# First mixer's input modulation split into a token half and a context half, part of it moved to GpSimd, with filler matmuls around the first conditioning product

A Trainium2 kernel in raw Bass, reviewed for correctness before it was run.

## The reference

~~~python
import math
import jax, jax.numpy as jnp
from jax import lax
import numpy as np
D_MODEL = 1024
BATCH = 1
SEQ = 256
DEPTH = 2
GRID_W = 64
CTX_LEN = 256
MLA_HEADS = 8
QK_NOPE = 64
QK_ROPE = 32
V_DIM = 64
Q_LORA = 256
KV_LORA = 128
Q_BLOCK = 128
ROPE_BASE = 10000.0
ATTN_SCALE = (QK_NOPE + QK_ROPE) ** -0.5
ATTN_W = MLA_HEADS * V_DIM
POOL_WINDOWS = (2, 4, 8, 16)
POOL_GROUPS = 4
POOL_W = D_MODEL // 2
POOL_GC = POOL_W // POOL_GROUPS
IN_W = Q_LORA + KV_LORA + QK_ROPE + POOL_W
IN_SPLITS = (Q_LORA, Q_LORA + KV_LORA, Q_LORA + KV_LORA + QK_ROPE)
MIX_W = ATTN_W + POOL_W
FNET_GROUPS = 4
FNET_GC = D_MODEL // FNET_GROUPS
D_FF_DENSE = 2816
N_EXPERTS = 8
TOP_K = 2
D_FF_EXPERT = 3584
N_EVEN = (DEPTH + 1) // 2
N_ODD = DEPTH // 2
EPS = 1e-6
kernel_name = "hybrid_mla_pool_fnet_moe_prefix_dit"
def rmsnorm(x, g):
    x32 = x.astype(jnp.float32)
    y = x32 * lax.rsqrt(jnp.mean(x32 * x32, axis=-1, keepdims=True) + EPS)
    return (y * g.astype(jnp.float32)).astype(x.dtype)
def modulate(x, g, shift, scale):
    return rmsnorm(x, g) * (1.0 + scale) + shift
def axial_rope_tables(rows, dtype):
    row = jnp.repeat(jnp.arange(rows), GRID_W).astype(jnp.float32)
    col = jnp.tile(jnp.arange(GRID_W), rows).astype(jnp.float32)
    half = QK_ROPE // 2
    inv = 1.0 / (ROPE_BASE ** (jnp.arange(0, half, 2, dtype=jnp.float32) / half))
    ang_r = row[:, None] * inv[None, :]
    ang_c = col[:, None] * inv[None, :]
    return (jnp.cos(ang_r).astype(dtype), jnp.sin(ang_r).astype(dtype),
            jnp.cos(ang_c).astype(dtype), jnp.sin(ang_c).astype(dtype))
def rotate(x, cos, sin):
    x1, x2 = jnp.split(x, 2, axis=-1)
    return jnp.concatenate([x1 * cos - x2 * sin, x1 * sin + x2 * cos], axis=-1)
def axial_rope(x, tabs):
    cos_r, sin_r, cos_c, sin_c = tabs
    xr, xc = jnp.split(x, 2, axis=-1)
    return jnp.concatenate([rotate(xr, cos_r, sin_r), rotate(xc, cos_c, sin_c)], axis=-1)
def mla_q(c_q, g_cq, w_uq):
    B, L, _ = c_q.shape
    q = (rmsnorm(c_q, g_cq) @ w_uq).reshape(B, L, MLA_HEADS, QK_NOPE + QK_ROPE)
    return q[..., :QK_NOPE], q[..., QK_NOPE:]
def mla_kv(c_kv, g_ckv, w_ukv):
    B, L, _ = c_kv.shape
    kv = (rmsnorm(c_kv, g_ckv) @ w_ukv).reshape(B, L, MLA_HEADS, QK_NOPE + V_DIM)
    return kv[..., :QK_NOPE], kv[..., QK_NOPE:]
def mla_attend(q_nope, q_rope, k_nope, k_rope, v):
    s = (jnp.einsum('bqhd,bkhd->bhqk', q_nope, k_nope)
         + jnp.einsum('bqhr,bkr->bhqk', q_rope, k_rope))
    p = jax.nn.softmax(s.astype(jnp.float32) * ATTN_SCALE, axis=-1).astype(v.dtype)
    return jnp.einsum('bhqk,bkhd->bqhd', p, v)
def mla_blocked(q_nope, q_rope, k_nope, k_rope, v):
    B, L, H, _ = q_nope.shape
    nb = L // Q_BLOCK
    def to_blocks(t):
        return jnp.moveaxis(t.reshape(B, nb, Q_BLOCK, *t.shape[2:]), 1, 0)
    out = lax.map(lambda qs: mla_attend(qs[0], qs[1], k_nope, k_rope, v),
                  (to_blocks(q_nope), to_blocks(q_rope)))
    return jnp.moveaxis(out, 0, 1).reshape(B, L, H * V_DIM)
def multiscale_pool(p, pool_w, pool_scale):
    B, L, _ = p.shape
    pg = p.reshape(B, L, POOL_GROUPS, POOL_GC)
    csum = jnp.cumsum(pg.astype(jnp.float32), axis=1)
    csum = jnp.concatenate([jnp.zeros_like(csum[:, :1]), csum], axis=1)
    t = jnp.arange(L)[:, None]
    w = jnp.array(POOL_WINDOWS)[None, :]
    lo = jnp.clip(t - w // 2, 0, L)
    hi = jnp.clip(t - w // 2 + w, 0, L)
    g = jnp.arange(POOL_GROUPS)[None, :]
    win_sum = csum[:, hi, g, :] - csum[:, lo, g, :]
    mean = win_sum / (hi - lo).astype(jnp.float32)[:, :, None]
    mixed = (mean - pg.astype(jnp.float32)).astype(p.dtype)
    y = jnp.einsum('blgc,gcd->blgd', mixed, pool_w).reshape(B, L, POOL_W)
    return y * pool_scale
def fourier_mix(h, w_out):
    B, L, D = h.shape
    hg = h.astype(jnp.float32).reshape(B, L, FNET_GROUPS, FNET_GC)
    f = jnp.fft.fft2(hg, axes=(1, 3), norm='ortho').real.astype(h.dtype)
    return f.reshape(B, L, D) @ w_out
def swiglu(h, w1, w3, w2):
    return (jax.nn.silu(h @ w1) * (h @ w3)) @ w2
def moe_swiglu(h, router_w, w1, w3, w2):
    logits = (h @ router_w).astype(jnp.float32)
    top_v, top_i = lax.top_k(logits, TOP_K)
    top_p = jax.nn.softmax(top_v, axis=-1)
    gates = jnp.sum(jax.nn.one_hot(top_i, N_EXPERTS, dtype=jnp.float32) * top_p[..., None],
                    axis=-2).astype(h.dtype)
    y = jnp.zeros_like(h)
    for e in range(N_EXPERTS):
        y = y + gates[..., e:e + 1] * swiglu(h, w1[e], w3[e], w2[e])
    return y
def setup_inputs(seed: int = 0) -> dict:
    key = jax.random.key(seed)
    ks = iter(jax.random.split(key, 32))
    D = D_MODEL
    HQ = MLA_HEADS * (QK_NOPE + QK_ROPE)
    HKV = MLA_HEADS * (QK_NOPE + V_DIM)
    def nrm(shape, scale):
        return jax.random.normal(next(ks), shape, jnp.float32) * scale
    return {
        "x": nrm((BATCH, SEQ, D), 1.0),
        "c": nrm((BATCH, D), 1.0),
        "ctx": nrm((BATCH, CTX_LEN, D), 1.0),
        "c_ctx": nrm((D,), 1.0),
        "ada_w": nrm((DEPTH, D, 6 * D), 0.5 * D ** -0.5),
        "ada_b": nrm((DEPTH, 6 * D), 0.02),
        "norm_mix_g": 1.0 + nrm((DEPTH, D), 0.02),
        "norm_ffn_g": 1.0 + nrm((DEPTH, D), 0.02),
        "mix_in_w": nrm((N_EVEN, D, IN_W), D ** -0.5),
        "cq_norm_g": 1.0 + nrm((N_EVEN, Q_LORA), 0.02),
        "ckv_norm_g": 1.0 + nrm((N_EVEN, KV_LORA), 0.02),
        "w_uq": nrm((N_EVEN, Q_LORA, HQ), Q_LORA ** -0.5),
        "w_ukv": nrm((N_EVEN, KV_LORA, HKV), KV_LORA ** -0.5),
        "pool_w": nrm((N_EVEN, POOL_GROUPS, POOL_GC, POOL_GC), POOL_GC ** -0.5),
        "pool_scale": 1.0 + nrm((N_EVEN, POOL_W), 0.02),
        "mix_out_w": nrm((N_EVEN, MIX_W, D), MIX_W ** -0.5),
        "ffn_w1": nrm((N_EVEN, D, D_FF_DENSE), D ** -0.5),
        "ffn_w3": nrm((N_EVEN, D, D_FF_DENSE), D ** -0.5),
        "ffn_w2": nrm((N_EVEN, D_FF_DENSE, D), D_FF_DENSE ** -0.5),
        "fnet_out_w": nrm((N_ODD, D, D), D ** -0.5),
        "router_w": nrm((N_ODD, D, N_EXPERTS), D ** -0.5),
        "moe_w1": nrm((N_ODD, N_EXPERTS, D, D_FF_EXPERT), D ** -0.5),
        "moe_w3": nrm((N_ODD, N_EXPERTS, D, D_FF_EXPERT), D ** -0.5),
        "moe_w2": nrm((N_ODD, N_EXPERTS, D_FF_EXPERT, D), D_FF_EXPERT ** -0.5),
        "final_g": 1.0 + nrm((D,), 0.02),
    }
def reference(x, c, ctx, c_ctx, ada_w, ada_b, norm_mix_g, norm_ffn_g, mix_in_w, cq_norm_g,
              ckv_norm_g, w_uq, w_ukv, pool_w, pool_scale, mix_out_w, ffn_w1, ffn_w3, ffn_w2,
              fnet_out_w, router_w, moe_w1, moe_w3, moe_w2, final_g):
    B, L, D = x.shape
    Lc = ctx.shape[1]
    ROWS = L // GRID_W
    tabs = axial_rope_tables(ROWS, x.dtype)
    tabs_q = tuple(t[:, None, :] for t in tabs)
    s_lat = jax.nn.silu(c)
    s_ctx = jax.nn.silu(c_ctx)[None, :]
    for i in range(DEPTH):
        sh1, sc1, g1, sh2, sc2, g2 = jnp.split((s_lat @ ada_w[i] + ada_b[i])[:, None, :], 6, axis=-1)
        cs1, cc1, cg1, cs2, cc2, cg2 = jnp.split((s_ctx @ ada_w[i] + ada_b[i])[:, None, :], 6, axis=-1)
        ctx_needed = any(j % 2 == 0 for j in range(i + 1, DEPTH))
        h = modulate(x, norm_mix_g[i], sh1, sc1)
        if i % 2 == 0:
            e = i // 2
            hc = modulate(ctx, norm_mix_g[i], cs1, cc1)
            cq_c, ckv_c, kr_c, pool_c = jnp.split(hc @ mix_in_w[e], IN_SPLITS, axis=-1)
            kn_c, v_c = mla_kv(ckv_c, ckv_norm_g[e], w_ukv[e])
            cq_l, ckv_l, kr_l, pool_l = jnp.split(h @ mix_in_w[e], IN_SPLITS, axis=-1)
            qn_l, qr_l = mla_q(cq_l, cq_norm_g[e], w_uq[e])
            kn_l, v_l = mla_kv(ckv_l, ckv_norm_g[e], w_ukv[e])
            qr_l = axial_rope(qr_l, tabs_q)
            kr_l = axial_rope(kr_l, tabs)
            attn_l = mla_blocked(qn_l, qr_l,
                                 jnp.concatenate([kn_l, kn_c], axis=1),
                                 jnp.concatenate([kr_l, kr_c], axis=1),
                                 jnp.concatenate([v_l, v_c], axis=1))
            pool_out_l = multiscale_pool(pool_l, pool_w[e], pool_scale[e])
            mix_l = jnp.concatenate([attn_l, pool_out_l], axis=-1) @ mix_out_w[e]
            if ctx_needed:
                qn_c, qr_c = mla_q(cq_c, cq_norm_g[e], w_uq[e])
                attn_c = mla_attend(qn_c, qr_c, kn_c, kr_c, v_c).reshape(B, Lc, ATTN_W)
                pool_out_c = multiscale_pool(pool_c, pool_w[e], pool_scale[e])
                mix_c = jnp.concatenate([attn_c, pool_out_c], axis=-1) @ mix_out_w[e]
        else:
            o = i // 2
            mix_l = fourier_mix(h, fnet_out_w[o])
            if ctx_needed:
                hc = modulate(ctx, norm_mix_g[i], cs1, cc1)
                mix_c = fourier_mix(hc, fnet_out_w[o])
        x = x + g1 * mix_l
        h = modulate(x, norm_ffn_g[i], sh2, sc2)
        if i % 2 == 0:
            x = x + g2 * swiglu(h, ffn_w1[i // 2], ffn_w3[i // 2], ffn_w2[i // 2])
        else:
            x = x + g2 * moe_swiglu(h, router_w[i // 2], moe_w1[i // 2], moe_w3[i // 2], moe_w2[i // 2])
        if ctx_needed:
            ctx = ctx + cg1 * mix_c
            hc = modulate(ctx, norm_ffn_g[i], cs2, cc2)
            if i % 2 == 0:
                ctx = ctx + cg2 * swiglu(hc, ffn_w1[i // 2], ffn_w3[i // 2], ffn_w2[i // 2])
            else:
                ctx = ctx + cg2 * moe_swiglu(hc, router_w[i // 2], moe_w1[i // 2], moe_w3[i // 2], moe_w2[i // 2])
    return rmsnorm(x, final_g)
_drawn_inputs = setup_inputs
def setup_inputs(seed=0):
    import zlib
    import numpy as np
    out = dict(_drawn_inputs(seed))
    spreads = {}
    factors = {'ctx': 4.238,
     'norm_mix_g': 6.921,
     'norm_ffn_g': 4.216,
     'cq_norm_g': 8.0,
     'ckv_norm_g': 8.0,
     'pool_scale': 6.458,
     'final_g': 2.851}
    for name, (base, spread) in spreads.items():
        noise = np.random.default_rng([zlib.crc32(name.encode()), seed]).standard_normal(out[name].shape)
        drawn = base * np.exp(spread * noise) if base else spread * noise
        out[name] = __import__('jax').numpy.asarray(drawn.astype(out[name].dtype))
    for name, factor in factors.items():
        out[name] = (out[name] * factor).astype(out[name].dtype)
    return out
~~~

## The kernel before

This version passed the check below.

Parts that the change does not touch are left out, as marked.

~~~python
import math
from contextlib import ExitStack
import numpy as np
import concourse.bass as bass
from concourse import mybir
F32 = mybir.dt.float32
F32R = mybir.dt.float32r
I32 = mybir.dt.int32
ALU = mybir.AluOpType
ACT = mybir.ActivationFunctionType
AX_X = mybir.AxisListType.X
P = 128
D = 1024
KD = D // P
T = 256
TC = 256
TA = T + TC
GRID_W = 64
HEADS, NOPE, ROPE, VD = 8, 64, 32, 64
QK = NOPE + ROPE
Q_LORA, KV_LORA = 256, 128
WINDOWS = (2, 4, 8, 16)
NG = 4
GC = D // NG
HALF_GC = GC // 2 + 1
F_DENSE, F_EXPERT, EXPERTS = 2816, 3584, 8
PAIR = 2 * P
GROUPS = F_DENSE // PAIR
BLOCK = 4 * P
BLOCKS = F_EXPERT // BLOCK
SCALE = float(QK) ** -0.5
EPS = 1e-6
CAP = 96
QUAD = 32
TRIPLES = CAP // QUAD
GROUP = 4
MAX_ROUNDS = -(-T // CAP)
TABLE = EXPERTS * (MAX_ROUNDS + 1)
UNIT = KD * 512
UNIT_SLOTS = 3
PIECE = 2048
RING = 14 * PIECE
FOURS = 4
STEPS = 12
PHASES = 4
SCRATCH = UNIT_SLOTS * UNIT
ADA_UNITS = 6 * D // 512
PARTS = 3
SPLITS_DENSE = 2
MIXER_BUFFERS = {"mixin": 3, "mixout": 4, "fnet": 3}
PRODUCTS = ((0, 0), (0, 1), (1, 0))
PAD = 8
PADDED = T + 2 * PAD
VEC = {}
# ... lines 55 to 59 left out
VECS = _at
CON = {}
# ... lines 62 to 66 left out
CONS = _at
# ... lines 68 to 81 left out
DENSE = dense_pieces()
EXPERT = expert_pieces()
assert BLOCKS == 7
STEP_OF = {("up", 0, 0): 0, ("up", 0, 1): 1, ("down", 3): 2, ("up", 1, 0): 3, ("up", 1, 1): 4, ("down", 0): 5,
           ("up", 2, 0): 6, ("up", 2, 1): 7, ("down", 1): 8, ("up", 3, 0): 9, ("up", 3, 1): 10, ("down", 2): 11}
STEP_LAST = STEP_OF["down", 3]
STEP_PIECES = {0: (0, 4), 1: (4, 4), 2: (40, 2), 3: (8, 4), 4: (12, 4), 5: (16, 4),
               6: (20, 4), 7: (24, 4), 8: (28, 4), 9: (32, 2), 10: (34, 2), 11: (36, 4)}
Y_ROWS = ((1, 1, 2, 0), (0, 1, 2, 2))
DOWN = ((0, 1, 0, 0, True), (0, 0, 1, 1, True), (0, 0, 2, 2, True), (0, 0, 0, 3, True),
        (1, 1, 0, 0, False), (0, 1, 1, 1, True), (0, 1, 2, 2, True), (1, 0, 0, 3, False),
        (1, 0, 1, 0, True), (1, 1, 1, 1, False), (1, 0, 2, 2, False), (1, 1, 2, 3, True))
DOWN_ENDS = (1, 4, 6, 7, 8, 9, 10, 11)
DENSE_UNITS = -(-len(DENSE) // 2)
HALVES = 2 * 12
HALF_LAG = 2
def constants():
# ... lines 99 to 111 left out
    put("iota8", np.tile(np.arange(EXPERTS), (P, 1)))
    slots = np.concatenate([QUAD * g + np.arange(QUAD) for rows in Y_ROWS for g in rows])
    put("slot_of", np.tile(slots, (P, 1)))
    put("first_slot", np.tile(1.0 + CAP * np.arange(MAX_ROUNDS + 1), (P, 1)))
# ... lines 116 to 133 left out
    put("edge", np.tile(edge.reshape(1, -1), (P, 1)))
# ... lines 135 to 145 left out
def build(nc, vec_d, con_d, rope_d, x_d, ctx_d, ada_d, mixa_d, mixb_d, attn_d, mixout_d, ffn_d,
          dft_d, fnet_d, router_d, moe_d, out_d):
    ctx = ExitStack()
    with ctx:
        def sb(name, cols, dt=F32):
            return ctx.enter_context(nc.sbuf_tensor(name, [P, cols], dt))
        def sem(name):
            return ctx.enter_context(nc.semaphore(name))
# ... lines 154 to 173 left out
        bank = [ctx.enter_context(nc.psum_tensor(f"bank{b}", [P, 512], F32)) for b in range(8)]
# ... lines 175 to 192 left out
        values = view(ring, scratch + 4096, 4, HEADS * VD)
        probs = view(ring, scratch + 6144, 4, TA)
        ctxT = view(ring, scratch + 8192, KD, TC)
        queries = view(ring, scratch + 8192, HEADS, T)
        lora_sq = view(ring, scratch + 10240, 2, 512)
        rope_tmp = view(ring, scratch + 10240, 512)
        probsT = [view(t, at + n * 4 * T, 4, T) for t, at in ((ring, scratch + 10240), (tail, 768)) for n in range(2)]
        h_plain = view(ring, scratch, KD, TA)
        pool0 = view(ring, scratch + 12288, NG, PADDED)
        pool_w = view(ring, scratch + 13376, NG, P)
        pool1 = view(ring, scratch + 4096, NG, PADDED)
        pool2 = view(ring, scratch + 4096 + NG * PADDED, NG, PADDED)
        cqT = view(ring, scratch + 14336, 2, T)
        ckvT = view(ring, scratch + 14848, TA)
        krT = view(ring, scratch + 15360, TA)
        ada_rows = view(ring, scratch + 15872, 512)
        square_l = view(ring, scratch, KD, T)
# ... lines 210 to 232 left out
        hidden_parts = [view(split, 6 * PIECE + n * 2 * 2 * T, 2, 2, T) for n in range(2)]
        h_in = [view(split, n * 4096, KD, TA) for n in range(2)]
        mixed = [view(split, 8192 + n * KD * T, KD, T) for n in range(2)]
        assert 4 * 2 * GC <= 3 * TRIPLES * 2 * P and 8 * (T + 1) <= 3328
# ... lines 237 to 248 left out
        pool_in = sem("pool_in")
        attn_in, rope_in, router_in = sem("attn_in"), sem("rope_in"), sem("router_in")
        unit_in = [sem(f"unit_in{i}") for i in range(UNIT_SLOTS)]
        unit_free = [sem(f"unit_free{i}") for i in range(UNIT_SLOTS)]
        piece_in = [[sem(f"piece_in{four}_{at}") for at in range(4)] for four in range(FOURS)]
        scratch_free = sem("scratch_free")
        cond_ready = sem("cond_ready")
        rows_ready, rows_taken, ada_ready, ada_taken = (
            sem("rows_ready"), sem("rows_taken"), sem("ada_ready"), sem("ada_taken"))
        rows_zero = sem("rows_zero")
        h_high, h_low = sem("h_high"), sem("h_low")
        squared, mean_ready, root_ready = sem("squared"), sem("mean_ready"), sem("root_ready")
        token_ready, rstd_spread = sem("token_ready"), sem("rstd_spread")
        scaled, h_ready = sem("scaled"), sem("h_ready")
        rooted, context_scaled = sem("rooted"), sem("context_scaled")
        gain_ready, in_high, in_low, pool_high = sem("gain_ready"), sem("in_high"), sem("in_low"), sem("pool_high")
        pads_zero = sem("pads_zero")
        mixa_ready, mixa_taken = sem("mixa_ready"), sem("mixa_taken")
        cq_taken, kv_taken = sem("cq_taken"), sem("kv_taken")
        lora_squared, lora_mean, lora_root, lora_ready = (
            sem("lora_squared"), sem("lora_mean"), sem("lora_root"), sem("lora_ready"))
        prep_ready, prep_act, prep_dve = sem("prep_ready"), sem("prep_act"), sem("prep_dve")
        kr_roped, kr_spread, pooled = sem("kr_roped"), sem("kr_spread"), sem("pooled")
        scores_ready, max_ready, exp_ready, probs_ready = (
            sem("scores_ready"), sem("max_ready"), sem("exp_ready"), sem("probs_ready"))
        probsT_ready, probsT_taken = sem("probsT_ready"), sem("probsT_taken")
        pv_ready, pv_taken = sem("pv_ready"), sem("pv_taken")
        pool_ready, pool_taken = sem("pool_ready"), sem("pool_taken")
        proj_ready, residual = sem("proj_ready"), sem("residual")
        high_ready, low_ready, used, ffn_ready = sem("high_ready"), sem("low_ready"), sem("used"), sem("ffn_ready")
        gate_ready, hidden_ready, hidden_high, hidden_low = (
# ... lines 280 to 303 left out
        def add_ada(part):
            for u in range(4):
                add(f"ada{part}_{u}", ada_d[part // PARTS, 4 * (part % PARTS) + u], UNIT)
        add_ada(0)
        add("mixa", mixa_d, KD * 512)
# ... lines 309 to 329 left out
        FOUR_SLOTS = (8, 12, 0, 4)
# ... lines 331 to 340 left out
        EARLY = {first_unit["ffn8"]: ((1, 0),), first_unit["ffn10"]: ((3, 3),), first_unit["ffn16"]: ((4, 2), (4, 3)),
                 first_unit["fnet"] + 1: ((4, 1),)}
        HALVES_AFTER = {first_unit[f"ffn{n}"]: [h for h in (2 * n - 5, 2 * n - 4) if 0 <= h < HALVES] for n in range(2, DENSE_UNITS)}
        assert sum(len(hs) for hs in HALVES_AFTER.values()) == HALVES
        MIXER = {"mixin": [(first_unit[name], k, cols) for name, cols in (("mixa", 512), ("mixb", 416))
# ... lines 346 to 348 left out
        MIXER_AT = {"mixin": 8192, "mixout": 0, "fnet": 4096}
# ... lines 350 to 368 left out
        MIX_BANKS, FFN_BANKS, FNET_BANKS = (0, 1, 4, 5), (4, 5, 6, 7), (4, 5, 6, 7)
        CHAN_BANKS, ROW_BANKS = (4, 5, 6, 7), (2, 3, 0, 1)
        RUNS = [(part, (0, 1, 2, 3), 6, 7) for part in range(PARTS)]
        SUM_BANKS = (2, 3, 2)
        RUN_OF = {(part, u): n for n, (part, us, _, _) in enumerate(RUNS) for u in us}
        PREP = [("kr", 0)] + [("q", p) for p in range(4)] + [(kind, p) for p in range(4) for kind in ("rot", "k")] \
            + [("v", p) for p in range(4)]
        PREP_BY = ["act" if kind in ("q", "k", "v") else "dve" for kind, _ in PREP]
        NPREP = 6
# ... lines 378 to 380 left out
        TOK_ORDER, TOK_BANKS = (0, 2, 1, 3), (1, 3, 2, 0)
        ITEMS = [(hd, q) for hd in range(HEADS) for q in range(2)]
        ADA_ITEMS = {n: (2, (n - 1) // 2) for n in range(1, 8, 2)}
        ADA_TAKES = {2: 1.5, 8: 2, 10: 2.5}
        block = ctx.enter_context(nc.Block())
        @block.sync
        def _(sp):
# ... lines 388 to 468 left out
            sp.wait_ge(stored, 4 * 16)
        @block.gpsimd
        def _(pool):
            n_step = [0]
            def link(ins):
                n_step[0] += 1
                ins.then_inc(pool_step, 1)
                pool.wait_ge(pool_step, n_step[0])
            nc.gpsimd.memset(ada_rows, 0.0).then_inc(rows_zero, 1)
            nc.gpsimd.memset(condp[:, :], 0.0).then_inc(rows_zero, 1)
            nc.gpsimd.memset(pool0[:, :, 0:PAD], 0.0).then_inc(pads_zero, 1)
            nc.gpsimd.memset(pool0[:, :, PAD + T:], 0.0).then_inc(pads_zero, 1)
            pool.wait_ge(rooted, 1)
            pool.wait_ge(ctx_in, 16)
            for k in range(KD):
                nc.gpsimd.tensor_tensor(h_all[:, k, T:TA], ctxT[:, k, :], rstd[:, T:TA], ALU.mult).then_inc(context_scaled, 1)
            pool.wait_ge(pads_zero, 2)
            pool.wait_ge(rows_zero, 2)
            pool.wait_ge(mixa_taken, 2)
            pool.wait_ge(in_high, KD)
            pool.wait_ge(in_low, KD)
            pool.wait_ge(con_in, 16)
            n2, n4, n8, n16 = PADDED - 1, PADDED - 3, PADDED - 7, PADDED - 15
            link(nc.gpsimd.tensor_tensor(pool1[:, :, 0:n2], pool0[:, :, 0:n2], pool0[:, :, 1:1 + n2], ALU.add))
            link(nc.gpsimd.tensor_tensor(pool2[:, 1:, 0:n4], pool1[:, 1:, 0:n4], pool1[:, 1:, 2:2 + n4], ALU.add))
            link(nc.gpsimd.tensor_tensor(pool1[:, 2:, 0:n8], pool2[:, 2:, 0:n8], pool2[:, 2:, 4:4 + n8], ALU.add))
            link(nc.gpsimd.tensor_tensor(pool2[:, 3:, 0:n16], pool1[:, 3:, 0:n16], pool1[:, 3:, 8:8 + n16], ALU.add))
            for g, w in enumerate(WINDOWS):
                at = (pool1 if g % 2 == 0 else pool2)[:, g, PAD - w // 2:PAD - w // 2 + T]
                link(nc.gpsimd.tensor_scalar(at, at, 1.0 / w, None, ALU.mult))
                for n, ends in enumerate((at[:, 0:PAD], at[:, T - PAD:T])):
                    fix = C("edge")[:, (2 * g + n) * PAD:(2 * g + n + 1) * PAD]
                    link(nc.gpsimd.tensor_tensor(ends, ends, fix, ALU.mult))
                rows = pool0[:, g, PAD:PAD + T]
                nc.gpsimd.tensor_tensor(rows, at, rows, ALU.subtract).then_inc(pooled, 1)
        @block.scalar
        def _(act):
# ... lines 506 to 510 left out
            act.wait_ge(ctx_in, 16)
            nc.scalar.activation(square[:, :, T:TA], ctxT, ACT.Square).then_inc(squared, 1)
            act.wait_ge(con_in, 16)
            def mixer_highs(name, lo=0, hi=None):
                for m in range(first_piece[name] + lo, first_piece[name] + (len(MIXER[name]) if hi is None else hi)):
                    if m - first_piece[name] >= MIXER_BUFFERS[name]:
                        act.wait_ge(mixer_used, m - MIXER_BUFFERS[name] + 1)
                    unit_wait(act, mixer_pieces[m][0])
                    nc.scalar.activation(mixer_part(m, 0), mixer_source(m), ACT.Copy).then_inc(mixer_high, 1)
            def per_token(b):
                return bank[b][:, 0:2 * P].rearrange("p (a b) -> p a b", a=2)[:, :, 0]
            def root(stage, source, out):
                act.wait_ge(mean_ready, stage + 1)
                nc.scalar.activation(out, source, ACT.Sqrt, bias=C("eps")).then_inc(root_ready, 1)
            def shifts(done, target, halves):
                for k in range(KD):
                    for n, (lo, shift) in enumerate(halves):
                        act.wait_ge(scaled, done + k * len(halves) + n + 1)
                        nc.scalar.activation(target[:, k, lo:lo + T], target[:, k, lo:lo + T], ACT.Identity,
                                             bias=shift(k)).then_inc(h_ready, 1)
            def adac(layer, part, k, who=0):
                at = 96 * layer + 2 * (KD * part + k) + who
                return ada[:, at:at + 1]
            root(0, bank[0][:, :], rstd[:, :])
            act.wait_ge(scaled, KD)
            act.wait_ge(context_scaled, KD)
            act.wait_ge(gain_ready, 1)
            for k in range(KD):
                for n in range(2):
                    ins = nc.scalar.activation(h_in[0][:, k, n * T:(n + 1) * T], h_all[:, k, n * T:(n + 1) * T], ACT.Identity,
                                               bias=adac(0, 0, k, n), scale=moda[:, n * KD + k:n * KD + k + 1])
                ins.then_inc(in_high, 1)
                if k % 2:
                    mixer_highs("mixin", k // 2, k // 2 + 1)
            mixer_highs("mixin", 4, 7)
            act.wait_ge(pads_zero, 2)
            for n in range(2):
                if n:
                    act.wait_ge(mixer_used, 4)
                else:
                    act.wait_ge(mixa_ready, 1)
                nc.scalar.activation(pool0[:, 2 * n:2 * n + 2, PAD:PAD + T],
                                     bank[1 + n][:, :].rearrange("p (a b) -> p a b", a=2), ACT.Copy).then_inc(mixa_taken, 1)
            mixer_highs("mixin", 7)
            act.wait_ge(mixer_used, 8)
            nc.scalar.activation(lora_sq[:, 0, :], bank[3][:, :], ACT.Square).then_inc(lora_squared, 1)
            nc.scalar.activation(lora_sq[:, 1, :], bank[4][:, :], ACT.Square).then_inc(lora_squared, 1)
            act.wait_ge(lora_mean, 2)
            nc.scalar.activation(rstd[:, 0:T], bank[0][:, 0:T], ACT.Sqrt, bias=C("eps"),
                                 scale=float(D) / Q_LORA).then_inc(lora_root, 1)
            nc.scalar.activation(lora_sq[:, 1, :], bank[1][:, :], ACT.Sqrt, bias=C("eps"),
                                 scale=float(D) / KV_LORA).then_inc(lora_root, 1)
            for n, (kind, p) in enumerate(PREP):
                if PREP_BY[n] != "act":
                    continue
                act.wait_ge(prep_ready, n + 1)
                b = bank[n % NPREP]
                if kind == "q":
                    nc.scalar.activation(queries[0:QK, 2 * p:2 * p + 2, :],
                                         b[0:QK, :].rearrange("p (a b) -> p a b", a=2), ACT.Copy).then_inc(prep_act, 1)
                elif kind == "k":
                    nc.scalar.activation(keys[0:NOPE, 2 * p, :], b[0:NOPE, :], ACT.Copy)
                    nc.scalar.activation(keys[0:NOPE, 2 * p + 1, :], b[NOPE:P, :], ACT.Copy).then_inc(prep_act, 1)
# ... lines 574 to 589 left out
            for n in range(len(ITEMS)):
# ... lines 591 to 593 left out
                if n >= 4:
                    act.wait_ge(probsT_ready, n - 3)
                nc.scalar.activation(probs[:, n % 4, :], bank[n % 3][:, :], ACT.Exp, bias=small[:, 32 + n:33 + n],
                                     scale=SCALE, accum_out=small[:, 48 + n:49 + n]).then_inc(exp_ready, 1)
            for n in range(len(ITEMS) - 3, len(ITEMS)):
                turn_probs(n)
            mixer_highs("mixout", 0, MIXER_BUFFERS["mixout"])
            for g in range(NG):
                act.wait_ge(pool_ready, g // 2 + 1)
                nc.scalar.activation(mixed[0][:, NG + g, :], bank[3 + g // 2][:, (g % 2) * T:(g % 2) * T + T], ACT.Copy,
                                     scale=V("pool_scale")[:, g:g + 1]).then_inc(pool_high, 1)
            mixer_highs("mixout", MIXER_BUFFERS["mixout"])
            unit_wait(act, first_unit["ffn0"])
            act.wait_ge(mixer_used, first_piece["mixout"] + 5)
# ... lines 608 to 618 left out
            for k in range(KD):
                act.wait_ge(scaled, KD + k + 1)
                nc.scalar.activation(h_parts[:, 0, k, :], h[:, k, :], ACT.Identity, bias=adac(0, 3, k)).then_inc(h_high, 1)
            for q in range(1, len(DENSE)):
                if q % 2 == 0:
# ... lines 624 to 677 left out
            def take_y(i, step):
                act.wait_ge(e_used, STEPS * i + step)
                for n in range(2):
                    nc.scalar.activation(y_parts[0][:, n * 512:(n + 1) * 512], bank[3 + n][:, :], ACT.Copy,
                                         scale=slot_gate[:, n:n + 1]).then_inc(y_high[n], 1)
            def gates(i, phase, first):
                n = P if phase == 3 else 2 * P
# ... lines 685 to 713 left out
        def _(dve):
            n_step = [0]
            def link(ins):
                n_step[0] += 1
                ins.then_inc(dve_step, 1)
                dve.wait_ge(dve_step, n_step[0])
            def rest(source, parts):
                return nc.vector.tensor_tensor(parts[1], source, plain(parts[0]), ALU.subtract)
            def mixer_lows(name, lo=0, hi=None):
                for m in range(first_piece[name] + lo, first_piece[name] + (len(MIXER[name]) if hi is None else hi)):
                    dve.wait_ge(mixer_high, m + 1)
# ... lines 725 to 727 left out
                    if m + 1 == len(mixer_pieces) or mixer_pieces[m + 1][0] != u:
                        dve.wait_ge(mixer_low, m + 1)
                        dve.sem_inc(unit_free[unit_slot(u)], 1)
            def modulation(slot, name, lo, layer, part, who=0):
                at = 96 * layer + 2 * KD * part + who
                scale = ada[:, at:at + 2 * KD - who].rearrange("p (a b) -> p a b", b=2)[:, :, 0] if who == 0 else \
# ... lines 734 to 742 left out
            def take_ada(run):
# ... lines 744 to 747 left out
                for who in range(2):
                    out = ada[:, at:at + n].rearrange("p (a b) -> p a b", b=2)[:, :, who]
                    ins = nc.vector.tensor_tensor(out, turned[:, :, who], V("ada_b")[:, at // 2:(at + n) // 2], ALU.add)
                ins.then_inc(ada_taken, 1)
                dve.wait_ge(ada_taken, run + 1)
            def reciprocal(stage):
                dve.wait_ge(root_ready, stage + 1)
                nc.vector.reciprocal(token_root, token_root).then_inc(token_ready, 1)
                dve.wait_ge(rstd_spread, stage)
            def scale(source, target, slot, b):
                for k in range(KD):
                    nc.vector.scalar_tensor_tensor(out=target[:, k, :], in0=source[:, k, :],
                                                   scalar=moda[:, slot * KD + k:slot * KD + k + 1],
                                                   in1=bank[b][:, T:2 * T], op0=ALU.mult, op1=ALU.mult).then_inc(scaled, 1)
            def dense_low(q):
# ... lines 763 to 765 left out
            def add_half(h):
# ... lines 767 to 771 left out
                for k in range(4):
                    weight = cond[:, 4 * (h % 2) + k, 0:1]
                    if h % 2 == 0 and k == 0:
                        ins = nc.vector.tensor_scalar(total, half_view(h)[:, k, :], weight, None, ALU.mult)
                    else:
                        ins = nc.vector.scalar_tensor_tensor(out=total, in0=half_view(h)[:, k, :], scalar=weight, in1=total,
                                                             op0=ALU.mult, op1=ALU.add)
                    if k < 3:
                        link(ins)
                ins.then_inc(half_free[h % 2], 1)
                dve.wait_ge(half_free[h % 2], u + 1)
                if h % 2:
                    dve.sem_inc(sum_ready, 1)
            def take_sums(r):
                dve.wait_ge(ada_ready, PARTS + r + 1)
                at = 96 + 32 * r
                link(nc.vector.scalar_tensor_tensor(out=ada[:, at:at + 32].rearrange("p (a b) -> p a b", b=2)[:, :, 0],
                                                    in0=bank[SUM_BANKS[r]][:, 0:16], scalar=float(D),
                                                    in1=V("ada_b")[:, at // 2:at // 2 + 16], op0=ALU.mult, op1=ALU.add))
# ... lines 791 to 795 left out
            def add_projected(name, banks, layer, part):
                for k in range(KD):
                    if name and k % 4 == 0:
                        dve.wait_ge(proj_ready, 2 * (name == "fnet") + k // 4 + 1)
                    elif name and k % 4 == 2:
                        dve.wait_ge(mixer_used, first_piece[name] + 4 * (k // 4 + 1))
                    elif not name and k % 2 == 0:
                        dve.wait_ge(ffn_ready, k // 2 + 1)
                    if name == "mixout" and k == 4:
# ... lines 805 to 807 left out
                    nc.vector.scalar_tensor_tensor(out=x[:, k, :], in0=bank[banks[k // 2]][:, (k % 2) * T:(k % 2) * T + T],
                                                   scalar=ada[:, at:at + 1], in1=x[:, k, :],
                                                   op0=ALU.mult, op1=ALU.add).then_inc(residual, 1)
            dve.wait_ge(vec_in, 16)
            dve.wait_ge(root_ready, 1)
            link(nc.vector.reciprocal(rstd[:, :], rstd[:, :]))
            nc.vector.memset(small[:, 28:29], 0.0).then_inc(rooted, 1)
            for k in range(KD):
                nc.vector.tensor_tensor(h_all[:, k, 0:T], x[:, k, :], rstd[:, 0:T], ALU.mult).then_inc(scaled, 1)
            take_rows(0)
            take_ada(0)
            modulation(0, "mix_g", 0, 0, 1)
            modulation(1, "mix_g", 0, 0, 1, who=1)
            nc.vector.memset(small[:, 29:30], 0.0).then_inc(gain_ready, 1)
            dve.wait_ge(scaled, KD)
            dve.wait_ge(context_scaled, KD)
            for k in range(KD):
                for n in range(2):
                    link(nc.vector.tensor_scalar(h_plain[:, k, n * T:(n + 1) * T], h_all[:, k, n * T:(n + 1) * T],
                                                 moda[:, n * KD + k:n * KD + k + 1], ada[:, 2 * k + n:2 * k + n + 1],
                                                 ALU.mult, ALU.add))
                dve.wait_ge(in_high, k + 1)
                rest(h_plain[:, k, :], [p[:, k, :] for p in h_in]).then_inc(in_low, 1)
                if k % 2:
                    mixer_lows("mixin", k // 2, k // 2 + 1)
            mixer_lows("mixin", 4)
            dve.wait_ge(mixer_used, 8)
            dve.wait_ge(lora_squared, 2)
            nc.vector.tensor_copy(cqT, bank[3][:, :].rearrange("p (a b) -> p a b", a=2)).then_inc(cq_taken, 1)
            nc.vector.tensor_copy(ckvT, bank[4][:, :]).then_inc(kv_taken, 1)
            nc.vector.tensor_copy(krT[0:QK, :], bank[5][0:QK, :]).then_inc(kv_taken, 1)
            dve.wait_ge(cq_taken, 1)
            dve.wait_ge(kv_taken, 2)
            dve.wait_ge(lora_root, 2)
            link(nc.vector.reciprocal(rstd[:, 0:T], rstd[:, 0:T]))
            for k in range(2):
                nc.vector.scalar_tensor_tensor(out=cqT[:, k, :], in0=cqT[:, k, :], scalar=V("cq_g")[:, k:k + 1],
                                               in1=rstd[:, 0:T], op0=ALU.mult, op1=ALU.mult).then_inc(lora_ready, 1)
            link(nc.vector.reciprocal(lora_sq[:, 1, :], lora_sq[:, 1, :]))
            nc.vector.scalar_tensor_tensor(out=ckvT, in0=ckvT, scalar=V("ckv_g"), in1=lora_sq[:, 1, :],
                                           op0=ALU.mult, op1=ALU.mult).then_inc(lora_ready, 1)
# ... lines 849 to 860 left out
            for n, (kind, p) in enumerate(PREP):
# ... lines 862 to 865 left out
                if kind == "kr":
                    ins = roped(lambda c: krT[NOPE:QK, 0:T], b, rope_tmp, 1)
                    ins.then_inc(kr_roped, 1)
                    dve.wait_ge(kr_roped, 1)
                    nc.vector.memset(small[:, 30:31], 0.0).then_inc(prep_dve, 1)
# ... lines 871 to 874 left out
            def attended(pair):
# ... lines 876 to 879 left out
                link(nc.vector.tensor_copy(parts[0], bank[5][:, 0:T]))
                rest(bank[5][:, 0:T], parts).then_inc(pv_taken, 1)
            def normalised(n):
                dve.wait_ge(exp_ready, n + 1)
# ... lines 884 to 947 left out
            rest(dft_rows, [p[:, :, :, 0:T] for p in rows_parts])
            rest(dft_rows[:, :, :, 0:1], [p[:, :, :, T:T + 1] for p in rows_parts]).then_inc(rows_low, 1)
            for f in range(8):
                dve.wait_ge(spec_high, f + 1)
                halves, into = half_of[f % 4], spectrum[f]
                rest(halves[:, :, 0:P], [p[:, :, 0:P] for p in into])
                rest(halves[:, :, 1:HALF_GC][:, :, ::-1], [p[:, :, P:GC] for p in into]).then_inc(spec_low, 1)
            mixer_lows("fnet", 0, 2)
            for f in range(4):
# ... lines 957 to 1021 left out
            def picks(i):
                for n in range(2):
                    for t in range(2):
                        ins = nc.vector.tensor_scalar(pick[:, n, t, :], C("slot_of")[:, n * P:(n + 1) * P],
                                                      rank_at[:, t, bass.ds(i, 1)], None, ALU.is_equal)
                ins.then_inc(pick_ready, 1)
            def group_picks(group):
                spots = [P, GROUP, CAP]
                for t in range(2):
                    ins = nc.vector.tensor_tensor(pick_group[:, t, :].rearrange("p (a b) -> p a b", a=GROUP),
                                                  C("slot_of")[:, P:P + CAP].unsqueeze(1).to_broadcast(spots),
                                                  rank_at[:, t, bass.ds(GROUP * group, GROUP)].unsqueeze(2).to_broadcast(spots),
                                                  ALU.is_equal)
                ins.then_inc(group_picked, 1)
            def token_low(n):
                f = TOK_ORDER[n]
# ... lines 1038 to 1052 left out
            def add_part(pair, last_turn=False):
                for k in (2 * pair, 2 * pair + 1):
# ... lines 1055 to 1058 left out
                    if last_turn:
                        ins.then_inc(residual, 1)
                if not last_turn:
                    ins.then_inc(part_added[pair], 1)
            def hidden(i, phase):
                n = P if phase == 3 else 2 * P
# ... lines 1065 to 1114 left out
        def _(pe):
# ... lines 1116 to 1134 left out
            def ada_turn(run):
# ... lines 1136 to 1141 left out
                last.then_inc(ada_ready, 1)
            def keep_warm(n, b):
                for _ in range(n):
                    mm(bank[b][:, 0:T], C("ident"), con[:, 0:T], start=True, stop=True)
            def sum_up(u):
# ... lines 1147 to 1154 left out
                if n == 3:
                    pe.wait_ge(sum_taken, u + 1)
                    pe.sem_inc(ada_ready, 1)
            def mean(stage, before, source, b, lo=0, hi=KD):
                for k in range(lo, hi):
                    pe.wait_ge(squared, before + k + 1)
                    for t in range(2):
                        last = mm(bank[b][:, t * P:(t + 1) * P], source[:, k, t * P:(t + 1) * P], C("mean"),
                                  start=(k == 0 and t == 0), stop=(k == KD - 1), skip_group_check=True)
                if hi == KD:
                    last.then_inc(mean_ready, 1)
            def spread_root(stage, b):
# ... lines 1167 to 1171 left out
            def project(name, source, banks, stage, before, b):
                for m in range(first_piece[name], first_piece[name] + len(MIXER[name])):
                    u, k0, cols, _ = mixer_pieces[m]
                    n = u - first_unit[name]
                    parts = [mixer_part(m, part).rearrange("p (a b) -> p a b", a=2) for part in range(2)]
                    pe.wait_ge(mixer_high, m + 1)
                    if name == "fnet" and n == 0:
                        pe.wait_ge(four_low, k0 // 2 + 1)
                    closing = k0 == KD - 2
                    for columns in ((0, 1), (2, 3)) if closing else ((0, 1, 2, 3),):
                        for left, right in PRODUCTS:
                            if left == 1:
                                pe.wait_ge(mixer_low, m + 1)
                            for j in columns:
                                c = 4 * n + j
                                for k in range(2):
                                    last = mm(bank[banks[c // 2]][:, (c % 2) * T:(c % 2) * T + T],
                                              parts[left][:, k, j * P:(j + 1) * P], source[right][:, k0 + k, :],
                                              start=((left, right) == PRODUCTS[0] and k0 + k == 0 and c % 2 == 0),
                                              stop=((left, right) == PRODUCTS[-1] and k0 + k == KD - 1), skip_group_check=True)
                        if closing and columns[0] == 0:
                            last.then_inc(proj_ready, 1)
                            if n == 1:
                                mean(stage, before, square_l, b, 0, 4)
                    last.then_inc(mixer_used, 1)
                mean(stage, before, square_l, b, 4)
            pe.wait_ge(con_in, 16)
            pe.wait_ge(cond_ready, 1)
            pe.wait_ge(squared, 2)
            for k in range(KD):
                last = mm(bank[0][:, :], C("mean"), square[:, k, :], start=(k == 0), stop=(k == KD - 1))
            last.then_inc(mean_ready, 1)
            for u in range(4):
                ada_unit(0, u)
            ada_turn(0)
            for m in range(len(MIXER["mixin"])):
                u, k0, cols, _ = mixer_pieces[m]
                parts = [mixer_part(m, part).rearrange("p (a b) -> p a b", a=2) for part in range(2)]
                if m < 4:
                    outs = [(bank[1 + j // 2][:, (j % 2) * T:(j % 2) * T + T], j * P, (j + 1) * P, T, j % 2 == 0) for j in range(4)]
                else:
                    outs = [(bank[3][:, j * T:j * T + T], j * P, (j + 1) * P, T, j == 0) for j in range(2)] \
                        + [(bank[4][:, :], 256, 384, TA, True), (bank[5][0:QK, :], 320, 416, TA, True)]
                pe.wait_ge(mixer_high, m + 1)
                for left, right in PRODUCTS:
                    if left == 1:
                        pe.wait_ge(mixer_low, m + 1)
                    elif m < 4:
                        pe.wait_ge(in_low if right else in_high, k0 + 2)
                    for j, (out, lo, hi, n, opens) in enumerate(outs):
                        for k in range(2):
                            last = mm(out, parts[left][:, k, lo:hi], h_in[right][:, k0 + k, 0:n],
                                      start=((left, right) == PRODUCTS[0] and k0 + k == 0 and opens),
                                      stop=((left, right) == PRODUCTS[-1] and k0 + k == KD - 1), skip_group_check=True)
                        if m == 3 and j == 1 and (left, right) == PRODUCTS[-1]:
                            last.then_inc(mixa_ready, 1)
                last.then_inc(mixer_used, 1)
            pe.wait_ge(lora_squared, 2)
            for k in range(2):
                last = mm(bank[0][:, 0:T], C("mean"), lora_sq[:, 0, k * T:(k + 1) * T], start=(k == 0), stop=(k == 1))
            last.then_inc(lora_mean, 1)
            pe.wait_ge(mixa_taken, 2)
            mm(bank[1][:, :], C("mean"), lora_sq[:, 1, :], start=True, stop=True).then_inc(lora_mean, 1)
            for u in range(2):
# ... lines 1236 to 1238 left out
            for n, (kind, p) in enumerate(PREP):
# ... lines 1240 to 1242 left out
                if kind == "kr":
                    pe.wait_ge(lora_root, 1)
                    last = mm(b[0:QK, 0:T], C("rot")[0:QK, :], krT[0:QK, 0:T], start=True, stop=True)
                elif kind == "q":
                    if p == 0:
                        pe.wait_ge(lora_root, 2)
                        pe.wait_ge(lora_ready, 2)
                    for j in range(2):
                        hd = 2 * p + j
                        for k in range(2):
                            last = mm(b[0:QK, j * T:(j + 1) * T], w_uq[:, k, hd * QK:(hd + 1) * QK], cqT[:, k, :],
                                      start=(k == 0), stop=(k == 1))
                elif kind == "k":
                    if p == 0:
                        pe.wait_ge(lora_ready, 3)
                    last = mm(b[:, :], w_ukv[:, 0, p * P:(p + 1) * P], ckvT, start=True, stop=True)
                elif kind == "rot":
                    pe.wait_ge(prep_act, p + 1)
                    last = mm(b[0:QK, :], C("rot")[0:QK, :], queries[0:QK, 2 * p:2 * p + 2, :], start=True, stop=True)
# ... lines 1262 to 1318 left out
            for q, (kind, g) in enumerate(DENSE):
# ... lines 1320 to 1342 left out
                for n, (w, right) in enumerate(parts):
# ... lines 1344 to 1353 left out
                    else:
                        w = w.rearrange("p (a b) -> p a b", a=KD)
                        for j in range(2):
                            for k in range(KD):
                                if q == 0 and n != 1 and j == 0:
                                    pe.wait_ge(h_low if right else h_high, k + 1)
                                last = mm(bank[kind == "w3"][:, j * T:(j + 1) * T],
                                          w[:, k, j * P:(j + 1) * P], h_parts[:, right, k, :],
# ... lines 1362 to 1549 left out
def kernel(**inputs):
# ... lines 1551 to 1593 left out
    for name, v in arrays.items():
        v = np.ascontiguousarray(v)
        given[f"in_{name}"] = v
        args.append(nc.dram_tensor(f"in_{name}", v.shape, mybir.dt.from_np(v.dtype), kind="ExternalInput").ap())
    args.append(nc.dram_tensor("out_xT", (P, KD * T), F32, kind="ExternalOutput").ap())
# ... lines 1599 to 1603 left out
~~~

## The change

The change lets the input projection of the first mixer start as soon as the latent tokens are modulated, without waiting for the context tokens. ScalarE produces all latent high parts first and interleaves the context high parts with the later weight pieces. GpSimd takes over the plain fp32 modulation of the context, announced through `plain_ready`, and VectorE forms the low parts one half at a time. Short runs of `keep_warm` matmuls around the first conditioning units keep the PE clock up while it waits for weights.

~~~diff
--- before.py
+++ after.py
@@ -260,8 +260,9 @@
         squared, mean_ready, root_ready = sem("squared"), sem("mean_ready"), sem("root_ready")
         token_ready, rstd_spread = sem("token_ready"), sem("rstd_spread")
         scaled, h_ready = sem("scaled"), sem("h_ready")
         rooted, context_scaled = sem("rooted"), sem("context_scaled")
+        plain_ready = sem("plain_ready")
         gain_ready, in_high, in_low, pool_high = sem("gain_ready"), sem("in_high"), sem("in_low"), sem("pool_high")
         pads_zero = sem("pads_zero")
         mixa_ready, mixa_taken = sem("mixa_ready"), sem("mixa_taken")
         cq_taken, kv_taken = sem("cq_taken"), sem("kv_taken")
@@ -481,13 +482,19 @@
             pool.wait_ge(rooted, 1)
             pool.wait_ge(ctx_in, 16)
             for k in range(KD):
                 nc.gpsimd.tensor_tensor(h_all[:, k, T:TA], ctxT[:, k, :], rstd[:, T:TA], ALU.mult).then_inc(context_scaled, 1)
+            pool.wait_ge(gain_ready, 1)
+            pool.wait_ge(context_scaled, KD)
+            for k in range(KD):
+                nc.gpsimd.tensor_scalar(h_plain[:, k, T:TA], h_all[:, k, T:TA], moda[:, KD + k:KD + k + 1],
+                                        ada[:, 2 * k + 1:2 * k + 2], ALU.mult, ALU.add).then_inc(plain_ready, 1)
             pool.wait_ge(pads_zero, 2)
             pool.wait_ge(rows_zero, 2)
             pool.wait_ge(mixa_taken, 2)
-            pool.wait_ge(in_high, KD)
+            pool.wait_ge(in_high, 2 * KD)
             pool.wait_ge(in_low, KD)
+            pool.wait_ge(plain_ready, KD)
             pool.wait_ge(con_in, 16)
             n2, n4, n8, n16 = PADDED - 1, PADDED - 3, PADDED - 7, PADDED - 15
             link(nc.gpsimd.tensor_tensor(pool1[:, :, 0:n2], pool0[:, :, 0:n2], pool0[:, :, 1:1 + n2], ALU.add))
             link(nc.gpsimd.tensor_tensor(pool2[:, 1:, 0:n4], pool1[:, 1:, 0:n4], pool1[:, 1:, 2:2 + n4], ALU.add))
@@ -531,27 +538,33 @@
             def adac(layer, part, k, who=0):
                 at = 96 * layer + 2 * (KD * part + k) + who
                 return ada[:, at:at + 1]
             root(0, bank[0][:, :], rstd[:, :])
+            def modulated(n, lo, hi):
+                for k in range(lo, hi):
+                    nc.scalar.activation(h_in[0][:, k, n * T:(n + 1) * T], h_all[:, k, n * T:(n + 1) * T], ACT.Identity,
+                                         bias=adac(0, 0, k, n), scale=moda[:, n * KD + k:n * KD + k + 1]).then_inc(in_high, 1)
+            mixer_highs("mixin", 0, 1)
             act.wait_ge(scaled, KD)
+            act.wait_ge(gain_ready, 1)
+            modulated(0, 0, 2)
+            mixer_highs("mixin", 1, 2)
+            modulated(0, 2, 4)
+            mixer_highs("mixin", 2, 3)
+            modulated(0, 4, 8)
+            mixer_highs("mixin", 3, 4)
             act.wait_ge(context_scaled, KD)
-            act.wait_ge(gain_ready, 1)
-            for k in range(KD):
-                for n in range(2):
-                    ins = nc.scalar.activation(h_in[0][:, k, n * T:(n + 1) * T], h_all[:, k, n * T:(n + 1) * T], ACT.Identity,
-                                               bias=adac(0, 0, k, n), scale=moda[:, n * KD + k:n * KD + k + 1])
-                ins.then_inc(in_high, 1)
-                if k % 2:
-                    mixer_highs("mixin", k // 2, k // 2 + 1)
-            mixer_highs("mixin", 4, 7)
+            for k in range(0, 6, 2):
+                modulated(1, k, k + 2)
+                mixer_highs("mixin", 4 + k // 2, 5 + k // 2)
             act.wait_ge(pads_zero, 2)
+            act.wait_ge(mixa_ready, 1)
             for n in range(2):
                 if n:
                     act.wait_ge(mixer_used, 4)
-                else:
-                    act.wait_ge(mixa_ready, 1)
                 nc.scalar.activation(pool0[:, 2 * n:2 * n + 2, PAD:PAD + T],
                                      bank[1 + n][:, :].rearrange("p (a b) -> p a b", a=2), ACT.Copy).then_inc(mixa_taken, 1)
+            modulated(1, 6, 8)
             mixer_highs("mixin", 7)
             act.wait_ge(mixer_used, 8)
             nc.scalar.activation(lora_sq[:, 0, :], bank[3][:, :], ACT.Square).then_inc(lora_squared, 1)
             nc.scalar.activation(lora_sq[:, 1, :], bank[4][:, :], ACT.Square).then_inc(lora_squared, 1)
@@ -819,19 +832,21 @@
             modulation(0, "mix_g", 0, 0, 1)
             modulation(1, "mix_g", 0, 0, 1, who=1)
             nc.vector.memset(small[:, 29:30], 0.0).then_inc(gain_ready, 1)
             dve.wait_ge(scaled, KD)
-            dve.wait_ge(context_scaled, KD)
             for k in range(KD):
-                for n in range(2):
-                    link(nc.vector.tensor_scalar(h_plain[:, k, n * T:(n + 1) * T], h_all[:, k, n * T:(n + 1) * T],
-                                                 moda[:, n * KD + k:n * KD + k + 1], ada[:, 2 * k + n:2 * k + n + 1],
-                                                 ALU.mult, ALU.add))
+                link(nc.vector.tensor_scalar(h_plain[:, k, 0:T], h_all[:, k, 0:T], moda[:, k:k + 1], ada[:, 2 * k:2 * k + 1],
+                                             ALU.mult, ALU.add))
                 dve.wait_ge(in_high, k + 1)
-                rest(h_plain[:, k, :], [p[:, k, :] for p in h_in]).then_inc(in_low, 1)
+                rest(h_plain[:, k, 0:T], [p[:, k, 0:T] for p in h_in]).then_inc(in_low, 1)
                 if k % 2:
                     mixer_lows("mixin", k // 2, k // 2 + 1)
-            mixer_lows("mixin", 4)
+            for k in range(KD):
+                dve.wait_ge(plain_ready, k + 1)
+                dve.wait_ge(in_high, KD + k + 1)
+                rest(h_plain[:, k, T:TA], [p[:, k, T:TA] for p in h_in]).then_inc(in_low, 1)
+                if k % 2:
+                    mixer_lows("mixin", 4 + k // 2, 5 + k // 2)
             dve.wait_ge(mixer_used, 8)
             dve.wait_ge(lora_squared, 2)
             nc.vector.tensor_copy(cqT, bank[3][:, :].rearrange("p (a b) -> p a b", a=2)).then_inc(cq_taken, 1)
             nc.vector.tensor_copy(ckvT, bank[4][:, :]).then_inc(kv_taken, 1)
@@ -1201,10 +1216,14 @@
             for k in range(KD):
                 last = mm(bank[0][:, :], C("mean"), square[:, k, :], start=(k == 0), stop=(k == KD - 1))
             last.then_inc(mean_ready, 1)
             for u in range(4):
+                if u == 3:
+                    keep_warm(10, 0)
                 ada_unit(0, u)
+            keep_warm(3, 0)
             ada_turn(0)
+            keep_warm(4, 0)
             for m in range(len(MIXER["mixin"])):
                 u, k0, cols, _ = mixer_pieces[m]
                 parts = [mixer_part(m, part).rearrange("p (a b) -> p a b", a=2) for part in range(2)]
                 if m < 4:
@@ -1215,10 +1234,10 @@
                 pe.wait_ge(mixer_high, m + 1)
                 for left, right in PRODUCTS:
                     if left == 1:
                         pe.wait_ge(mixer_low, m + 1)
-                    elif m < 4:
-                        pe.wait_ge(in_low if right else in_high, k0 + 2)
+                    else:
+                        pe.wait_ge(in_low if right else in_high, KD * (m // 4) + k0 + 2)
                     for j, (out, lo, hi, n, opens) in enumerate(outs):
                         for k in range(2):
                             last = mm(out, parts[left][:, k, lo:hi], h_in[right][:, k0 + k, 0:n],
                                       start=((left, right) == PRODUCTS[0] and k0 + k == 0 and opens),
~~~

## The check

The check is the build for the chip, then a run in the instruction-level simulator with its race detector on. The run must end, and the outputs must be finite and agree with the reference within bounds. The ways it can end:

A. it passes
B. a data race: two accesses to the same memory (SBUF, PSUM or DRAM) that nothing orders, a PSUM bank conflict among them
C. a semaphore race: a wait that different increments can meet, or an increment or clear that is not ordered with a wait and can change what the wait sees
D. deadlock or hang: instructions wait on each other for ever, whether the build finds the cycle, the simulator stops, or the run times out
E. NaN or inf turns up in an output or on the way
F. wrong values: finite, but they differ from the reference by more than the check allows
G. a read of memory that was never written or still holds another tile's data, or an access out of bounds
H. the build refuses the kernel: no space, an operand or instruction that the hardware rules do not allow, or a check of the builder such as low-precision accumulation
I. the chip stops the program with an error

## The review, before the run

**Counts of `in_high` and `in_low`.** ScalarE now raises `in_high` 16 times: 1–8 for the latents in k order, 9–16 for the context. VectorE raises `in_low` in the same order. PE waits for `KD * (m // 4) + k0 + 2`, so pieces 0–3 need 2, 4, 6, 8 and pieces 4–7 need 10, 12, 14, 16. Pieces 0–3 read only `0:T`. Pieces 4–7 read up to `TA`, and a count of 10 already covers every latent. Each semaphore has a single incrementing engine, so no wait is ambiguous.

**Deadlock.**
- High piece 3 waits for `mixer_used` 1. PE piece 0 needs `in_high` 2, `in_low` 2 and `mixer_low` 1, all produced earlier.
- High pieces 4, 5 and 6 wait for 2, 3 and 4, which need latent work only.
- High piece 7 waits for 5. PE piece 4 needs `in_high` 10 and `in_low` 10, and `in_low` 10 needs `plain_ready` 2.
- VectorE at context k=6 waits for `in_high` 15, and `modulated(1, 6, 8)` comes before piece 7.
- GpSimd waits for `gain_ready`, which needs nothing later from GpSimd.
- ScalarE now takes piece 0 of `mixa` before `scaled`. That load depends on slots PE frees, not on later ScalarE work.

No cycle found.

**`h_plain`.** GpSimd writes columns `T:TA` and VectorE writes `0:T`, so they are disjoint. GpSimd's write follows `rooted`, hence `mean_ready`, so the squares have been read. VectorE waits `plain_ready` k+1 before `rest`. Later overwriters come after PE's `in_low` 16, which implies all eight GpSimd writes.

**`h_all`.** If `pool1`/`pool2` cover it, the guard holds: `in_high` 2·KD for ScalarE, `in_low` KD for VectorE (latents only now), `plain_ready` KD for GpSimd itself.

**`moda`, `ada`.** `gain_ready` follows both modulations. Index `2 * k + 1` matches `adac(0, 0, k, 1)`, and `KD + k` matches the `moda` index `n * KD + k` of ScalarE's `scale` at n = 1. The arithmetic is the same fp32 multiply and add.

**Mixer buffers and banks 1, 2.** Three buffers are still guarded by `mixer_used`. Hoisting `mixa_ready` leaves the order of both reads unchanged.

**Bank 0, the place that deserves the least trust.** PE writes the mean squares into `bank[0][:, :]` and raises `mean_ready`. ScalarE then reads all 512 columns in `root(0, bank[0][:, :], rstd[:, :])` and raises `root_ready`.

The new PE code runs `ada_unit` for u = 0, 1, 2 and then `keep_warm(10, 0)`, which writes `bank[0][:, 0:T]`. To be safe, PE must have waited for something ScalarE or VectorE signals after that read. PE's last visible acquisitions are `con_in`, `cond_ready` and `squared` 2, all before the root.

The body of `ada_unit` is not shown. Its natural waits are the arrivals of units 0–2, which come from DMAs into the first three slots and cannot depend on the root. The wait for unit 3 comes after this filler run.

`keep_warm(3, 0)` has the same problem. Unit 3's load depends on PE freeing slot 0, not on ScalarE. Only `keep_warm(4, 0)` looks safe: `ada_turn(0)` should wait for the rows VectorE takes, and `take_rows(0)` follows VectorE's `root_ready` wait.

So the filler write and the Sqrt read of the same bank have no happens-before edge. Unit loads of 2 MiB each make the read finish first in time, so the values would probably be right, but the detector asks for order. The Trainium skill, "PSUM — Partial Sum Buffer", says the hardware does not arbitrate a PE write against a ScalarE access to one bank and quadrant. A `pe.wait_ge(root_ready, 1)` before the first filler run, or an unused bank, would close it.

**Written bits.** The next real use of bank 0, the lora mean, opens with `start=True`, so the filler leaves no stale accumulation.

**Build.** One more semaphore, and GpSimd `tensor_scalar` with two fp32 per-partition scalars; both look legal.

Chances: A 24%, B 66%, C 2%, D 3%, E 1%, F 1%, G 1%, H 2%, I 0%.
Forecast: B.

## The result

The version failed with a data race.

~~~text
PsumBankConflict: PSUM bank conflict (core 0): PE WRITE(bank0) and the earlier Activation READ(bank0) both use PSUM bank 0, partitions 0-31, and nothing orders them: the earlier instruction is Activation instruction #4 and engine PE is only synchronized with Activation instructions through #3. Two engines may not access one 2048-byte PSUM bank within the same 32-partition quadrant at the same time, reads included and whether or not their bytes overlap (here partitions 0-127 on Activation and 0-127 on PE): the bank is one single-ported RAM per partition and the hardware does not arbitrate. On trn2 the NEFF runs to completion and NRT reports TRAINIUM_NC_ERROR_TYPE_PSUM_COLLISION (NRT_EXEC_COMPLETED_WITH_ERR, code 1004), a colliding read can return corrupted data and a colliding Activation or DVE write is mostly dropped; measured for every pairing of a PE write, an Activation read or write and a DVE read or write in one block, clean across quadrants and across banks. Order the two with a semaphore wait, or put them on different banks. (neuron-cc's scheduler fences such pairs, in a pass concourse does not run; Tile serializes the accesses to each PSUM bank.)
Prior Instruction I-962 : ACT Activation wait:S[mean_ready]>=1 out=[dt.float32@rstd_set:[[512, 128], [1, 512]]] in=[dt.float32@bank0_set:[[512, 128], [1, 512]], dt.float32@con_set+812:[[821, 128], [1, 1]], 1, 0] func=ActivationFunctionType.Sqrt  update:S[root_ready]++1
Current Instruction I-3834 :  PE Matmult out=[dt.float32@bank0_set:[[512, 128], [1, 256]]] in=[dt.float32@con_set:[[821, 128], [1, 256]], dt.float32@con_set:[[821, 128], [1, 128]]] start_tensor_calc=True stop_tensor_calc=True tile_size=(128, 128) tile_position=(0, 0) 
~~~

## The repair

A later version passed the same check. Against the failing version:

~~~diff
--- before.py
+++ after.py
@@ -1212,23 +1212,23 @@
                 mean(stage, before, square_l, b, 4)
             pe.wait_ge(con_in, 16)
             pe.wait_ge(cond_ready, 1)
             pe.wait_ge(squared, 2)
             for k in range(KD):
                 last = mm(bank[0][:, :], C("mean"), square[:, k, :], start=(k == 0), stop=(k == KD - 1))
             last.then_inc(mean_ready, 1)
             for u in range(4):
                 if u == 3:
-                    keep_warm(10, 0)
+                    keep_warm(10, 5)
                 ada_unit(0, u)
-            keep_warm(3, 0)
+            keep_warm(3, 5)
             ada_turn(0)
-            keep_warm(4, 0)
+            keep_warm(4, 5)
             for m in range(len(MIXER["mixin"])):
                 u, k0, cols, _ = mixer_pieces[m]
                 parts = [mixer_part(m, part).rearrange("p (a b) -> p a b", a=2) for part in range(2)]
                 if m < 4:
                     outs = [(bank[1 + j // 2][:, (j % 2) * T:(j % 2) * T + T], j * P, (j + 1) * P, T, j % 2 == 0) for j in range(4)]
                 else:
                     outs = [(bank[3][:, j * T:j * T + T], j * P, (j + 1) * P, T, j == 0) for j in range(2)] \
                         + [(bank[4][:, :], 256, 384, TA, True), (bank[5][0:QK, :], 320, 416, TA, True)]
                 pe.wait_ge(mixer_high, m + 1)
~~~

## Why

**The fault.** The change adds filler matmuls on bank 0:

- `if u == 3:` with `keep_warm(10, 0)`, then
- `keep_warm(3, 0)`, then
- `keep_warm(4, 0)`.

Each filler executes `mm(bank[b][:, 0:T], C("ident"), con[:, 0:T], start=True, stop=True)`, so with b = 0 it writes columns 0–255 of bank 0. That bank holds the mean squares which ScalarE may still have to read.

**Order of events.**
1. PE waits for `con_in`, `cond_ready` and `pe.wait_ge(squared, 2)`. It then writes all 512 columns of bank 0 and raises `mean_ready`.
2. ScalarE waits for `mean_ready` and runs `root(0, bank[0][:, :], rstd[:, :])`, a Sqrt that reads all 512 columns and raises `root_ready`. The mean write is therefore ordered before the read.
3. PE goes through the conditioning units and reaches the filler. Nothing it has waited for lies behind the Sqrt.

The message agrees with this. The prior instruction is the Sqrt, with `wait:S[mean_ready]>=1` and a bank 0 input of 512 columns. The current one is a PE matmul with a 256-column output in bank 0 and both inputs from `con_set`, which is the filler's shape.

PE is synchronised through Activation instruction #3. That fits the context `Square`, whose `squared` increment PE waited for and which precedes the Sqrt in ScalarE's printed code. The Sqrt is #4, one instruction too far.

The version before had no such gap. The next printed PE write to bank 0 was the lora mean after `pe.wait_ge(lora_squared, 2)`. ScalarE raises that semaphore long after the Sqrt.

**Which filler.** The three runs execute in PE program order, and all of them lie behind `mean_ready`. The first run should therefore meet the conflict first, so I-3834 most likely belongs to `keep_warm(10, 0)`. The message does not name the trip.

**The repair.** It changes only the bank argument of the three calls, from 0 to 5. In the printed code bank 5 is next written by PE itself, through `(bank[5][0:QK, :], 320, 416, TA, True)`. VectorE first reads it, for `krT`, after `dve.wait_ge(mixer_used, 8)`.

Until then no other engine touches the bank in the lines shown, and PE's own writes land in issue order. The real projection opens with `start=True`, so filler data and written bits do not leak into `krT`. This cures the race, since the filler and the Sqrt no longer use the same bank. It does not merely silence the detector.

`keep_warm(10, 5)` removes what is most likely the reported pair. `keep_warm(3, 5)` removes a like pair, the Sqrt against the second run, unless the left-out body of `ada_unit` waits on something later than the Sqrt. `keep_warm(4, 5)` may not have been needed: the run does not settle whether `ada_turn(0)` already carries an order through VectorE, which takes the rows after its `root_ready` wait.

The rest of the change (`plain_ready`, the split `in_high` and `in_low` counts, the GpSimd modulation) stands unaltered in the version that passed. It had no part in the failure.

Another cure would be `pe.wait_ge(root_ready, 1)` before the first filler run. It was not run, and it would hold PE until the Sqrt is done.

## On a chip

It can do harm if the filler and the Sqrt overlap in time: the tool message and the skill page "PSUM — Partial Sum Buffer" both say the hardware does not arbitrate, the run ends with code 1004, and the colliding read can return wrong data, here the token norms in `rstd`. If the filler came first, its product would replace the mean squares in columns 0–255 before the Sqrt read them. Whether either would happen on a chip depends on when the conditioning units arrive and when ScalarE reaches the Sqrt, and nothing shown measures that.

## The review in hindsight

The review forecast the right letter and pair: the Sqrt in `root(0, bank[0][:, :], rstd[:, :])` against the filler in `bank[0][:, 0:T]`. The deciding step was listing what PE had acquired before the filler, "`con_in`, `cond_ready` and `squared` 2, all before the root". The tool's "only synchronized with Activation instructions through #3" confirms it. Of its two proposed cures, moving to an unused bank is what the repair did.

One argument was weaker than it sounded. "Unit loads of 2 MiB each make the read finish first in time" assumes the loads are still on their way when the mean is written. The DMA order is in lines left out, and the loads may have been queued early. The simulator did see the read first, but that does not show the margin on a chip.

The statement that `keep_warm(4, 0)` looks safe rested on what `ada_turn(0)` "should wait for". The review worded it as such, and the run leaves it open.

## What to carry to other kernels

Filler matmuls are real PSUM writes, so pick their bank as carefully as for a result: list every engine that may still be reading or writing that bank and find the wait on PE that comes after that access. A wait that orders a producer before its reader says nothing about the producer's next write to the same bank. Disjoint columns do not help either, because collisions go by bank and 32-partition quadrant. For a candidate bank, check its earlier readers and writers, check that its next users on other engines are gated on later PE work, check that no accumulation group is open in it (the filler's `start=True` clears that group's written bits), and check that the next real group opens with `start=True`.
